# A change to a kernel

A Trainium2 kernel in raw Bass. Each change is traced through the code before it is run; then its result is given, and at the end why.

## The inputs

From the reference program:

~~~python
D_MODEL = 1024
BATCH = 1
SEQ = 256
DEPTH = 2
N_MIXERS = 4
NORM_EPS = 1e-6
Q_BLOCK = 128
ROPE_THETA = 10000.0
FFN_HIDDEN = -(-(8 * D_MODEL // 3) // 256) * 256
HEAD_DIM = 64
NSA_HEADS = D_MODEL // HEAD_DIM
NSA_GROUPS = 4
NSA_CMP_STRIDE = 16
NSA_CMP_LEN = 2 * NSA_CMP_STRIDE
NSA_CMP_HIDDEN = 4 * HEAD_DIM
NSA_SEL_LEN = 64
NSA_N_SEL = 16
NSA_N_LOCAL = 2
NSA_WINDOW = 512
NSA_IN = NSA_HEADS * HEAD_DIM + 6 * NSA_GROUPS * HEAD_DIM + 3 * NSA_HEADS
MLA_HEADS = D_MODEL // 64
MLA_Q_LORA = 3 * D_MODEL // 8
MLA_KV_LORA = D_MODEL // 4
MLA_NOPE = 64
MLA_ROPE = 32
MLA_V = 64
MLA_IN = MLA_Q_LORA + MLA_KV_LORA + MLA_ROPE
RET_HEADS = D_MODEL // 256
RET_QK = 256
RET_V = 2 * RET_QK
RET_CHUNK = 128
RET_IN = 2 * RET_HEADS * RET_QK + 2 * RET_HEADS * RET_V
SSD_INNER = 2 * D_MODEL
SSD_HEADDIM = 64
SSD_HEADS = SSD_INNER // SSD_HEADDIM
SSD_GROUPS = 4
SSD_STATE = 128
SSD_CONV = 4
SSD_CHUNK = 128
SSD_CONV_CH = SSD_INNER + 2 * SSD_GROUPS * SSD_STATE
~~~

The reference program's inputs, by name, type and shape:

~~~text
x: float32 [1, 256, 1024]
c: float32 [1, 1024]
positions: int32 [1, 256]
ada_w: float32 [2, 1024, 6144]
ada_b: float32 [2, 6144]
norm_mix: float32 [2, 1024]
norm_ffn: float32 [2, 1024]
ffn_w_in: float32 [2, 1024, 5632]
ffn_w_out: float32 [2, 2816, 1024]
nsa_w_in: float32 [1, 1024, 2608]
nsa_q_norm: float32 [1, 64]
nsa_k_norm: float32 [1, 3, 64]
nsa_cmp_pe: float32 [1, 2, 32, 64]
nsa_cmp_w1: float32 [1, 2, 2048, 256]
nsa_cmp_w2: float32 [1, 2, 256, 64]
nsa_w_out: float32 [1, 1024, 1024]
mla_w_in: float32 [1, 1024, 672]
mla_q_a_norm: float32 [1, 384]
mla_kv_a_norm: float32 [1, 256]
mla_w_q_b: float32 [1, 384, 1536]
mla_w_kv_b: float32 [1, 256, 2048]
mla_q_norm: float32 [1, 96]
mla_k_norm: float32 [1, 96]
mla_w_out: float32 [1, 1024, 1024]
ret_w_in: float32 [0, 1024, 6144]
ret_gn_w: float32 [0, 2048]
ret_w_out: float32 [0, 2048, 1024]
ssd_w_in: float32 [0, 1024, 5152]
ssd_conv_w: float32 [0, 4, 3072]
ssd_conv_b: float32 [0, 3072]
ssd_dt_bias: float32 [0, 32]
ssd_a_log: float32 [0, 32]
ssd_d: float32 [0, 32]
ssd_norm: float32 [0, 2048]
ssd_w_out: float32 [0, 2048, 1024]
~~~

## The kernel

This version passes the check below. Parts that the changes do not touch are left out, as marked.

~~~python
from contextlib import ExitStack
import numpy as np
import concourse.bass as bass
from concourse import mybir
F32 = mybir.dt.float32
F32R = mybir.dt.float32r
BF16 = mybir.dt.bfloat16
I32 = mybir.dt.int32
ACT = mybir.ActivationFunctionType
ALU = mybir.AluOpType
X = mybir.AxisListType.X
P = 128
S = 256
T = S // P
D = 1024
KD = D // P
# ... lines 17 to 20 left out
H = 16
DH = 64
G = 4
R = H // G
STRIDE = 16
CLEN = 32
NCMP = S // STRIDE - 1
# ... lines 28 to 31 left out
QL, KVL, ROT, NOPE = 384, 256, 32, 64
DQ = NOPE + ROT
QU = R * DQ
MLA_IN = QL + KVL + ROT
FH = 2816
HU = 256
FU = FH // HU
FK = FH // P
NSEG = 12
RING = 4
# ... lines 42 to 52 left out
OUT0 = GATE0 + 2
UP0 = OUT0 + 8
DOWN0 = UP0 + 4 * FU
IN1 = DOWN0 + FK
INB1 = IN1 + 4
KVB1 = INB1 + 2
QB1 = KVB1 + 4
OUT1 = QB1 + 8
UP1 = OUT1 + 8
DOWN1 = UP1 + 4 * FU
END = DOWN1 + FK
NSA_UNITS = {KVC0: 1024, KVS0: 1536, KVW0: 2048, QA0: 0, QB0: 512}
UNIT_EMPTIED = ["act"] * 8 + ["dve"] * (2 + FU + 2) + ["act"] * 10 + ["dve"] * (2 + FU + 2)
U_KVC, U_KVS, U_KVW, U_CMPK, U_QA, U_CMPV, U_QB, U_GATE = range(8)
U_OUT0, U_UP0 = 8, 10
U_DOWN0 = U_UP0 + FU
# ... lines 69 to 71 left out
U_OUT1 = U_QB1 + 4
U_UP1 = U_OUT1 + 2
U_DOWN1 = U_UP1 + FU
# ... lines 75 to 78 left out
T_H0 = _batches(4, "st")
T_KVC = _batches(2, "act")
T_SC = _batches(1, "act")
T_K = _batches(4, "act")
# ... lines 83 to 87 left out
T_HF0 = _batches(4, "st")
T_HID0 = _batches(FU, "st")
T_H1 = _batches(4, "st")
T_CQ = _batches(3, "st")
# ... lines 92 to 95 left out
T_HF1 = _batches(4, "st")
T_HID1 = _batches(FU, "st")
def count_before(owners, n, who):
    return sum(o == who for o in owners[:n])
def stationary_number(batch):
    return count_before(TP_EMPTIED, batch, "st")
def trunk(nc, x_in, c_in, positions, ada_w, ada_b, norm_mix, norm_ffn, ffn_w_in, ffn_w_out,
# ... lines 103 to 106 left out
    with ctx:
        def sb(name, shape, dt, stack=ctx):
            return stack.enter_context(nc.sbuf_tensor(name, shape, dt))
        def sem(name):
            return ctx.enter_context(nc.semaphore(name))
# ... lines 112 to 117 left out
        st_hi = sb("st_hi", [P, KD, S], F32R)
        st_lo = sb("st_lo", [P, KD, S], F32R)
        gate_rows = sb("gate_rows", [P, 2, D], F32)
        scratch = sb("scratch", [P, 2 * D], F32)
        tfull = sb("tfull", [P, 2, 512], F32)
# ... lines 123 to 128 left out
        gain_cols = sb("gain_cols", [P, 4, KD], F32)
        ada_cols = sb("ada_cols", [P, NSEG, KD], F32)
        scale_cols = sb("scale_cols", [P, 4, KD], F32)
# ... lines 132 to 134 left out
        lat_gains = sb("lat_gains", [P, 5], F32)
# ... lines 136 to 142 left out
        stat = sb("stat", [P, 8, 32], F32)
# ... lines 144 to 147 left out
        lin = [ctx.enter_context(nc.psum_tensor(f"lin{n}", [P, 512], F32)) for n in range(4)]
        tp = [ctx.enter_context(nc.psum_tensor(f"tp{n}", [P, 512], F32)) for n in range(2)]
        sc = [ctx.enter_context(nc.psum_tensor(f"sc{n}", [P, 512], F32)) for n in range(2)]
        score = [sc[0], sc[1], lin[2], lin[3]]
        CMP_BANKS = [lin[2], lin[3], lin[0], lin[1]]
# ... lines 153 to 188 left out
            q1_t = sb("q1_t", [P, H, S], F32, mla)
            k1_t = sb("k1_t", [P, H, S], F32, mla)
# ... lines 191 to 203 left out
        landed = [sem(f"landed{n}") for n in range(RING)]
        hi_ready = sem("hi_ready")
        lo_ready = sem("lo_ready")
        slot_used = sem("slot_used")
        unit_empty_act = sem("unit_empty_act")
        unit_empty_dve = sem("unit_empty_dve")
        unit_empty = {"act": unit_empty_act, "dve": unit_empty_dve}
        tp_filled = sem("tp_filled")
# ... lines 212 to 218 stand in the diff
        ada_bias = [sem(f"ada_bias{n}") for n in range(2)]
        ada_used = sem("ada_used")
        acc_zero = sem("acc_zero")
        acc_dve = sem("acc_dve")
        acc_pool = sem("acc_pool")
        ada_red = sem("ada_red")
# ... lines 225 to 230 stand in the diff
        cond_ready = sem("cond_ready")
# ... lines 232 to 236 left out
        resid = sem("resid")
# ... lines 238 to 409 left out
        def _(pool):
            steps = [0]
            def link(ins):
                steps[0] += 1
                ins.then_inc(pool_step, 1)
                pool.wait_ge(pool_step, steps[0])
# ... lines 416 to 448 left out
            for seg in range(2, NSEG):
# ... lines 450 to 454 left out
                for kt in range(KD):
# ... lines 456 to 460 left out
                    add = nc.gpsimd.tensor_tensor(acc, acc, chunk, ALU.add)
# ... lines 462 to 465 left out
            for u in (0, 2):
                pool.wait_ge(q_scaled, u + 1)
                v = q_tok[:, :, QU * u:QU * u + QU].rearrange("p t (h d) -> p t h d", h=R)
                link(rotate(nc.gpsimd, link, scratch[:, 512:1024], v[:, :, :, NOPE:DQ], R, q_factors))
                pool.sem_inc(q_rotated, 1)
        @block.scalar
# ... lines 472 to 477 stand in the diff
                act.wait_ge(act_step, steps[0])
            def high(s, i=None, landed_at=None):
                if s % 2 == 0:
                    b = s // 2
                    act.wait_ge(landed[b % RING], LANDED[b] if landed_at is None else landed_at)
                if s >= RING or i is not None:
                    act.wait_ge(slot_used, at(i, s - RING + 1, 8))
                nc.scalar.activation(part_of(w_hi, s), raw_part(s), ACT.Copy).then_inc(hi_ready, 1)
            def high_to(n):
                while made[0] < n:
                    high(made[0])
# ... lines 489 to 506 stand in the diff
            def attention(n_items, item0, tp0, prob_b, prob_tb):
                for n in range(n_items + 2):
                    if n < n_items:
# ... lines 510 to 512 left out
                        if n >= 3:
                            act.wait_ge(tp_filled, tp0 + n - 2)
                        for t in range(T):
                            w = (t + 1) * P
                            c0 = t * P
                            e = nc.scalar.activation(
                                prob_b[:, n % 3, c0:c0 + w], score[n % 4][:, c0:c0 + w], ACT.Exp,
                                bias=nmax[:, n % 4, t:t + 1],
# ... lines 521 to 527 left out
            def feed_forward(up, down, unit0, tp0):
                def unit(u, i=None):
                    for q in range(4):
                        s = up + 4 * u + 4 + q
                        b = s // 2
                        if q == 2 and (u > 0 or i is not None):
                            batch = tp0 + u - 1
                            act.wait_ge(tp_filled, at(i, batch + 1, 2))
                            nc.scalar.activation(hid_hi[:, bass.ds(at(i, (u - 1) * 512, 1024), 512)],
                                                 tp[batch % 2][:], ACT.Copy).then_inc(st_high, 1)
                        stride = 32
                        if i is not None or s < down:
                            lv = at(i, LANDED[b], stride)
                        else:
                            lv = LANDED[b]
                        high(s, i, lv)
                    act.wait_ge(slot_used, at(i, up + 4 * u + 4, 8))
                    for t in range(T):
                        nc.scalar.activation(silu_a[:, u % 2, t, :], lin[2 * ((unit0 + u) % 2) + t][:, 0:HU],
                                             ACT.Silu).then_inc(silu_ready, 1)
                unit(0)
                with act.Fori(0, (FU - 3) // 2) as i:
                    unit(1, i)
                    unit(2, i)
                unit(FU - 2)
                unit(FU - 1)
# ... lines 554 to 560 stand in the diff
            act.wait_ge(cond_landed, 32)
            nc.scalar.activation(cond[:], cond[:], ACT.Silu).then_inc(cond_ready, 1)
# ... lines 563 to 574 stand in the diff
                for t in range(T):
                    ev = nc.scalar.activation(dst[:, t, c0:c0 + n], lin[2 * (unit % 2) + t][:, 0:n], ACT.Copy)
                ev.then_inc(unit_empty_act, 1)
            def blocks_high(b):
                act.wait_ge(a_full, b + 1)
                nc.scalar.activation(a_hi[:].rearrange("p m c -> p (m c)"), scratch[:], ACT.Copy).then_inc(a_high, 1)
            def compressed_hidden(b, unit, s_end):
                high_to(s_end + 4)
# ... lines 583 to 588 stand in the diff
            for b in range(2):
                act.wait_ge(tp_filled, T_KVC + b + 1)
                nc.scalar.activation(kv_t[:, b, :], tp[(T_KVC + b) % 2][:], ACT.Copy).then_inc(tp_empty_act, 1)
                act.wait_ge(tp_empty_act, b + 1)
                for odd in range(2):
                    src = kv_t[64 * odd:64 * odd + 64, b, :].rearrange("p (j s) -> p j s", j=2)
                    act.dma_start(z[0:64, b, odd::2, :], src).then_inc(z_done, 16)
                    act.dma_start(z[64:128, b, odd::2, 0:S - 1], src[:, :, 1:S]).then_inc(z_done, 16)
# ... lines 597 to 609 left out
            for b in range(2):
                for m in range(2):
                    batch = T_K + 2 * b + m
# ... lines 613 to 619 left out
            for t in range(T):
                act.wait_ge(cmp_maxed, t + 1)
                nc.scalar.activation(tfull[:, t, :], tfull[:, t, :], ACT.Exp).then_inc(cmp_exped, 1)
            for t in range(T):
                act.wait_ge(tp_filled, T_PC + t + 1)
                nc.scalar.activation(probc_t[:, t, :], tp[(T_PC + t) % 2][:], ACT.Copy).then_inc(tp_empty_act, 1)
# ... lines 626 to 639 stand in the diff
                unit_done(s_end)
# ... lines 641 to 645 left out
            act.wait_ge(unit_empty_act, count_before(UNIT_EMPTIED, U_IN1 + 2, "act"))
            for n, (c0, w) in enumerate(((0, QL), (QL, KVL), (QL + KVL, ROT))):
                for t in range(T):
                    at0 = (2 * n + t) * QL if n < 2 else 4 * QL + t * ROT
                    nc.scalar.activation(scratch[:, at0:at0 + w],
# ... lines 651 to 657 stand in the diff
                unit_done(KVB1 + u + 1)
# ... lines 659 to 665 left out
            def heads_copied(batch, j, dst, which):
                act.wait_ge(tp_filled, batch + 1)
                nc.scalar.activation(dst[0:DQ, 2 * j:2 * j + 2, :].rearrange("p h s -> p (h s)"),
                                     tp[batch % 2][0:DQ, :], ACT.Copy,
                                     scale=qk_gain_cols[0:DQ, which:which + 1]).then_inc(tp_empty_act, 1)
            for u in range(4):
                high_to(QB1 + 2 * u + 2 + 4)
                unit_done(QB1 + 2 * u + 2)
                for t in range(T):
                    bank = lin[2 * ((U_QB1 + u) % 2) + t][:, 0:QU]
# ... lines 676 to 686 left out
            act.wait_ge(tp_filled, T_P1)
# ... lines 688 to 697 stand in the diff
            steps = [0]
            made = [0]
            counts = {"scaled": 0, "st": 0, "root": 0, "squares": 0, "resid": 0, "red": 0, "item": 0,
                      "step": 0}
            def link(ins):
                steps[0] += 1
                ins.then_inc(dve_step, 1)
                dve.wait_ge(dve_step, steps[0])
# ... lines 706 to 709 left out
            def low_to(n):
                while made[0] < n:
                    low(made[0])
                    made[0] += 1
            def reciprocal_roots(n, widths):
# ... lines 715 to 725 left out
                for _ in range(3):
                    link(nc.vector.scalar_tensor_tensor(a, y, -0.5, y, ALU.mult, ALU.mult))
# ... lines 728 to 761 stand in the diff
                nc.vector.tensor_tensor(lo, tp[batch % 2][:], hi.bitcast(F32), ALU.subtract).then_inc(st_ready, 1)
            def ada_columns(seg):
                counts["red"] += 1
                dve.wait_ge(ada_red, seg + 1)
                nc.vector.tensor_copy(ada_cols[:, seg, :], sc[seg % 2][:, 0:KD]).then_inc(ada_out, 1)
            def ada_row(seg, row):
                dve.wait_ge(ada_red, seg + 1)
                nc.vector.tensor_copy(gate_rows[:, row, 0:512], sc[0][:])
                nc.vector.tensor_copy(gate_rows[:, row, 512:D], sc[1][:]).then_inc(ada_out, 1)
            def modulation(norm, scale_seg):
# ... lines 772 to 794 stand in the diff
                link(nc.vector.tensor_tensor(squares_buf, src, src, ALU.mult))
                return nc.vector.tensor_reduce(stat[:, 0, n_cols:n_cols + groups], squares_buf, X, ALU.add)
            def attention(n_items, tp0, prob_tb, emit_step, finish_step=lambda k: None,
                          before=lambda n: None):
                for n in range(n_items + R + 3):
                    before(n)
                    if n < n_items:
# ... lines 802 to 804 left out
                        bank = score[n % 4]
# ... lines 806 to 808 left out
                    if 2 <= n < n_items + 2 and TP_EMPTIED[tp0 + n - 2] == "dve":
                        b = tp0 + n - 2
                        dve.wait_ge(tp_filled, b + 1)
                        nc.vector.tensor_copy(prob_tb[:, (n - 2) % 2, 0:3 * P],
                                              tp[b % 2][:, 0:3 * P]).then_inc(tp_empty_dve, 1)
                    if n >= 2 * R and n % R == 0:
                        emit_step(n // R - 2)
                    if n >= 2 * R + 2 and n % R == 2:
                        finish_step(n // R - 2)
            def feed_forward(up, down, unit0, tp0, at_end=()):
                st0 = counts["st"]
                def unit(u, i=None):
                    for q in range(4):
                        s = up + 4 * u + 4 + q
                        if q == 2 and (u > 0 or i is not None):
                            batch = tp0 + u - 1
                            dve.wait_ge(st_high, at(i, st0 + u, 2))
                            cols = bass.ds(at(i, (u - 1) * 512, 1024), 512)
                            nc.vector.tensor_tensor(hid_lo[:, cols], tp[batch % 2][:],
                                                    hid_hi[:, cols].bitcast(F32),
                                                    ALU.subtract).then_inc(st_ready, 1)
                        low(s, i)
                    for t in range(T):
                        dve.wait_ge(silu_ready, at(i, silu0 + T * u + t + 1, 2 * T))
                        ins = nc.vector.tensor_tensor(hid[:, u % 2, t, :], silu_a[:, u % 2, t, :],
                                                      lin[2 * ((unit0 + u) % 2) + t][:, HU:2 * HU], ALU.mult)
                    ins.then_inc(unit_empty_dve, 1)
                silu0 = counts["silu"] if "silu" in counts else 0
                unit(0)
                with dve.Fori(0, (FU - 3) // 2) as i:
                    unit(1, i)
                    unit(2, i)
                for seg in at_end:
                    ada_columns(seg)
                unit(FU - 2)
                unit(FU - 1)
                counts["silu"] = silu0 + T * FU
                made[0] = down + 4
                low_to(down + 5)
                counts["st"] = st0 + FU - 1
                low_from_tp(tp0 + FU - 1, hid_hi[:, (FU - 1) * 512:FU * 512], hid_lo[:, (FU - 1) * 512:FU * 512])
# ... lines 850 to 857 left out
            for bits in (7, 8, 8):
                scale = 2.0 ** (bits - 1 - np.floor(np.log2(left)))
# ... lines 860 to 885 left out
            for a in range(2 * KD):
                seg, kt = divmod(a, KD)
# ... lines 888 to 890 left out
                dve.wait_ge(landed[b % RING], 16 * (b // RING + 1))
                if a > 0:
                    dve.wait_ge(ada_used, a)
                nc.vector.scalar_tensor_tensor(ada_acc[:, seg, :], raw_half(a), cond[:, kt:kt + 1],
                                               ada_acc[:, seg, :], ALU.mult, ALU.add).then_inc(ada_used, 1)
            dve.wait_ge(small_in, N_SMALL)
            link(nc.vector.tensor_scalar(nsa_gains[:, 0:1], nsa_gains[:, 0:1], float(DH ** -0.5), None, ALU.mult))
            normalise_x()
# ... lines 899 to 906 stand in the diff
                    sq = qsq[:, t * 256:(t + 1) * 256].rearrange("p (g d) -> p g d", g=G)
                    link(group_norm(src, t * G, G, DH, sq))
                reciprocal_roots(T * G, [(T * G, DH)])
                for t in range(T):
                    for u in range(2):
                        src = proj[:, t, c0:c0 + G * DH].rearrange("p (g d) -> p g d", g=G)
                        dst = kdup_o[:, b, t * 512:(t + 1) * 512].rearrange("p (g u d) -> p g u d", g=G, u=2)
# ... lines 914 to 939 left out
            def normed_queries(half_of):
# ... lines 941 to 946 left out
                for t in range(T):
                    src = proj[:, t, c0:c0 + D // 2].rearrange("p (h d) -> p h d", d=DH)
# ... lines 949 to 956 left out
            blocks(0)
            blocks_low()
            low_to(16)
            dve.wait_ge(unit_empty_act, 3)
            normed_keys(1, 2048)
            low_to(18)
            blocks(1)
            low_to(20)
            blocks_low()
            low_to(24)
            dve.wait_ge(unit_empty_act, 5)
            normed_queries(0)
            low_to(28)
            low_to(30)
            dve.wait_ge(unit_empty_act, 7)
            normed_queries(1)
            nc.vector.memset(k_odd[0:64], 0.0)
# ... lines 974 to 988 left out
            dve.wait_ge(tp_filled, T_KC + 1)
            for u in range(2):
                half_p = slice(64 * u, 64 * u + 64)
                ins = nc.vector.tensor_scalar(kc_t[half_p, u].rearrange("p g c -> p (g c)"),
                                              tp[T_KC % 2][half_p, 0:P], nsa_gains[half_p, 1:2], None, ALU.mult)
            ins.then_inc(tp_empty_dve, 1)
            ada_row(2, 0)
            ada_columns(3)
            for t in range(T):
                dve.wait_ge(cmp_scored, t + 1)
                s4 = lin[t][:].rearrange("p (h c) -> p h c", c=CP)
                mx = cstat[:, t, :]
# ... lines 1001 to 1060 left out
            def odd_heads(u):
                batch = T_Q1 + 2 * u + 1
                dve.wait_ge(tp_filled, batch + 1)
                nc.vector.tensor_scalar(q1_t[0:DQ, R * u + 2:R * u + 4, :].rearrange("p h s -> p (h s)"),
                                        tp[batch % 2][0:DQ, :], qk_gain_cols[0:DQ, 0:1], None,
                                        ALU.mult).then_inc(tp_empty_dve, 1)
            def output_low(batch0):
                for m in range(4):
                    low_from_tp(batch0 + m, st_hi[:, 2 * m:2 * m + 2, :].rearrange("p k s -> p (k s)"),
# ... lines 1070 to 1098 stand in the diff
            reciprocal_roots(6, [(2, QL), (2, KVL), (2, ROT)])
            for n, (c0, w) in enumerate(((0, QL), (QL, KVL), (QL + KVL, ROT))):
                for t in range(T):
# ... lines 1102 to 1110 stand in the diff
            link(nc.vector.tensor_scalar(qk_gain_cols[:, 0:1], qk_gain_cols[:, 0:1], float(DQ ** -0.5), None,
                                         ALU.mult))
# ... lines 1113 to 1170 left out
            def output_weights(n):
                if n % R == 1 and n < H:
                    low_to(OUT1 + n // R + 1)
# ... lines 1174 to 1190 stand in the diff
            def three(bank, a_h, a_l, w_h, w_l, first, last):
                nc.tensor.matmul(bank, a_h, w_h, start=first, stop=False)
                nc.tensor.matmul(bank, a_h, w_l, start=False, stop=False)
                return nc.tensor.matmul(bank, a_l, w_h, start=False, stop=last)
            def wait_unit(unit, i=None):
# ... lines 1196 to 1198 left out
                pe.wait_ge(unit_empty[who], at(i, count_before(UNIT_EMPTIED, unit - 1, who), 2))
# ... lines 1200 to 1253 left out
            def reduce_columns(seg):
                wait_acc(seg)
                for k in range(KD):
                    ins = nc.tensor.matmul(sc[seg % 2][:, k:k + 1], ada_acc[:, seg % 2, k * P:(k + 1) * P],
                                           ones[:, 0:1], start=True, stop=True)
                ins.then_inc(ada_red, 1)
            def reduce_row(seg):
                wait_acc(seg)
                for n in range(2):
                    ins = nc.tensor.matmul(sc[n][:], ones[:], ada_acc[:, seg % 2, 512 * n:512 * n + 512],
                                           start=True, stop=True)
                ins.then_inc(ada_red, 1)
            def attention(n_items, item0, tp0, step0, q_of, k_of, v_of, prob_b, prob_tb,
                          before=lambda n: None):
                for n in range(n_items + 3):
# ... lines 1269 to 1284 left out
                    if n >= 3:
# ... lines 1286 to 1290 left out
                        bank = lin[step % 2]
# ... lines 1292 to 1295 left out
                        nc.tensor.matmul(bank[:, lo:lo + DH], pt[:, P:2 * P], v_of(i, 0), start=True, stop=False)
                        ins = nc.tensor.matmul(bank[:, lo:lo + DH], pt[:, 2 * P:3 * P], v_of(i, 1),
                                               start=False, stop=True)
                        if r == R - 1:
                            ins.then_inc(pv_done, 1)
            def feed_forward(up, down, unit0, tp0, tp_h, up_reduce=(), down_reduce=lambda: None):
                st_h, hid0 = stationary_number(tp_h), stationary_number(tp0)
                def one(u, i=None):
                    wait_unit(unit0 + u, i)
                    for q in range(4):
                        s = up + 4 * u + q
                        pe.wait_ge(lo_ready, at(i, s + 1, 8))
                        for j in range(2):
                            k = 2 * q + j
                            if j == 0 and u == 0 and i is None:
                                pe.wait_ge(st_ready, st_h + q + 1)
# ... lines 1312 to 1318 left out
                def hidden(u, i=None):
                    batch = tp0 + u
# ... lines 1321 to 1327 left out
                    ins.then_inc(tp_filled, 1)
                one(0)
                with pe.Fori(0, (FU - 3) // 2) as i:
                    one(1, i)
                    one(2, i)
                for seg in up_reduce:
                    reduce_columns(seg)
                one(FU - 2)
# ... lines 1336 to 1356 stand in the diff
            transposed_x(T_H0)
# ... lines 1358 to 1367 left out
            for b in range(2):
                c0 = 1024 + 256 * b
                transposes(T_KVC + b, [proj[:, t, c0 + P * j:c0 + P * (j + 1)] for j in range(2) for t in range(T)])
            unit(U_KVW, KVW0, FOUR, 512, stationary)
            compress(0, U_CMPK, CMPK0)
            unit(U_QA, QA0, FOUR, 512, stationary)
            compress(1, U_CMPV, CMPV0)
            unit(U_QB, QB0, FOUR, 512, stationary)
            pe.wait_ge(unit_empty_act, 6)
            transposes(T_SC, [tfull[:, 0, j * P:(j + 1) * P] for j in range(4)])
            unit(U_GATE, GATE0, [[0, 1, 2, 3], [4, 5, 6, 7]], 48, stationary)
            pe.wait_ge(*emptied(T_SC))
            for b in range(2):
                for k in range(2):
                    ins = nc.tensor.matmul(sc[0][:, b * DH:(b + 1) * DH],
                                           sc_t[:, (2 * b + k) * P:(2 * b + k + 1) * P], w2[:, b, k, :],
# ... lines 1384 to 1390 left out
            for part in range(2):
                next_tokens()
                for m in range(2 * part, 2 * part + 2):
                    transposes(T_Q + m, [proj[:, t, k * P:(k + 1) * P] for k in (2 * m, 2 * m + 1)
                                         for t in range(T)])
            next_tokens()
            transposes(T_KC, [scratch[:, 2 * DH:4 * DH]])
            reduce_row(2)
            reduce_columns(3)
            pe.wait_ge(*emptied(T_KC))
            for t in range(T):
                nc.tensor.matmul(lin[t][:].rearrange("p (u c) -> p u c", u=2), ident_b[:],
                                 cmp_mask[:, t, :].unsqueeze(1).broadcast_to([P, 2, H // 2 * CP]),
# ... lines 1404 to 1441 left out
                return proj[:, t, c0:c0 + DH]
# ... lines 1443 to 1452 stand in the diff
                reduce_columns(9)
            feed_forward(UP0, DOWN0, U_UP0, T_HID0, T_HF0, (6, 7), gate_and_shift)
            transposed_x(T_H1)
            unit(U_IN1, IN1, FOUR, 512, stationary, st_wait(stationary_number(T_H1)))
            unit(U_IN1 + 1, INB1, [[0, 1, 2, 3], [4, 5, 6, 7]], 160, stationary)
            reduce_columns(10)
            xn[0] += 1
            pe.wait_ge(xn_ready, xn[0])
            transposes(T_CQ, [proj1[:, t, k * P:(k + 1) * P] for k in (3, 4) for t in range(T)])
            transposes(T_CQ + 1, [proj1[:, t, k * P:(k + 1) * P] for k in (0, 1) for t in range(T)])
            transposes(T_CQ + 2, [proj1[:, t, 2 * P:3 * P] for t in range(T)])
            pe.wait_ge(*emptied(T_CQ))
            for u in range(4):
                unit(U_KVB1 + u, KVB1 + u, [[3, 4]], 512, stationary)
            pe.wait_ge(*emptied(T_CQ + 2))
# ... lines 1468 to 1484 left out
            pe.wait_ge(ada_out, 11)
            attention(H, 2 * H, T_P1, 8,
                      lambda n, t: q1_t[:, n, t * P:(t + 1) * P],
                      lambda n, tiles: k1_t[:, n, 0:tiles * P],
                      lambda n, t: v_tok[:, t, n, :], prob1, prob1_t)
# ... lines 1490 to 1497 stand in the diff
        'nsa_w_in', 'nsa_q_norm', 'nsa_k_norm', 'nsa_cmp_pe', 'nsa_cmp_w1', 'nsa_cmp_w2', 'nsa_w_out',
# ... lines 1499 to 1514 left out
~~~

## The check

Each version is built for the chip and then run in the instruction-level simulator with its race detector on. The run must end, and the outputs must be finite and agree with the reference within bounds. A version can fail by a data race, a semaphore race, a deadlock, NaN or inf, wrong values, a read of memory that it has not written, or a refusal by the build. The simulator fills memory that was never written with NaN and refuses most reads of bytes that still belong to an earlier tile.

## Change 1, to the kernel above

~~~diff
--- before.py
+++ after.py
@@ -212,7 +212,6 @@
         tp_empty_act = sem("tp_empty_act")
         tp_empty_dve = sem("tp_empty_dve")
         tp_empty = {"act": tp_empty_act, "dve": tp_empty_dve}
-        t_scaled = sem("t_scaled")
         st_high = sem("st_high")
         st_ready = sem("st_ready")
         ada_landed = [sem(f"ada_landed{n}") for n in range(ARING)]
@@ -225,6 +224,8 @@
         ada_out = sem("ada_out")
         consts = sem("consts")
         inv_ready = sem("inv_ready")
+        half_done = sem("half_done")
+        scales_ready = sem("scales_ready")
         squares = sem("squares")
         xn_ready = sem("xn_ready")
         cond_landed = sem("cond_landed")
@@ -472,6 +473,7 @@
         def _(act):
             steps = [0]
             made = [0]
+            scaled_count = [0]
             def link(ins):
                 steps[0] += 1
                 ins.then_inc(act_step, 1)
@@ -489,18 +491,38 @@
                     made[0] += 1
             def unit_done(s_end):
                 act.wait_ge(slot_used, s_end)
-            def squares_of_x(update):
+            def squares_of_x(k, n):
                 for t in range(T):
-                    if update == 0:
+                    if k == 0:
                         act.wait_ge(x_in_done, 16)
                     else:
-                        act.wait_ge(resid, update)
-                    nc.scalar.activation(scratch[:, t * D:(t + 1) * D], x[:, t, :], ACT.Square,
-                                         accum_out=stat[:, 0, t:t + 1]).then_inc(squares, 1)
-            def high_from_tfull(k0, nk, n_scaled):
-                act.wait_ge(t_scaled, n_scaled + 1)
-                nc.scalar.activation(st_hi[:, k0:k0 + nk, :], tfull[:, n_scaled % 2, 0:nk * S].rearrange(
+                        act.wait_ge(resid, 4 * (k - 1) + 2 * n + t + 1)
+                    nc.scalar.activation(scratch[:, (2 * n + t) * 512:(2 * n + t + 1) * 512],
+                                         x[:, t, 512 * n:512 * n + 512], ACT.Square,
+                                         accum_out=stat[:, 0, 2 * n + t:2 * n + t + 1]).then_inc(squares, 1)
+            def scaled_high(batch, k0, nk, scale, shift=None):
+                m = stationary_number(batch)
+                parity = scaled_count[0] % 2
+                scaled_count[0] += 1
+                act.wait_ge(tp_filled, batch + 1)
+                if m >= 2:
+                    act.wait_ge(st_ready, m - 1)
+                for k in range(nk):
+                    src = tp[batch % 2][:, k * S:(k + 1) * S]
+                    dst = tfull[:, parity, k * S:(k + 1) * S]
+                    if shift is None:
+                        ins = nc.scalar.activation(dst, src, ACT.Copy, scale=scale[:, k:k + 1])
+                    else:
+                        ins = nc.scalar.activation(dst, src, ACT.Identity, scale=scale[:, k:k + 1],
+                                                   bias=shift[:, k:k + 1])
+                link(ins)
+                nc.scalar.activation(st_hi[:, k0:k0 + nk, :], tfull[:, parity, 0:nk * S].rearrange(
                     "p (k s) -> p k s", k=nk), ACT.Copy).then_inc(st_high, 1)
+            def modulated(norm, batch0, shift_seg):
+                act.wait_ge(scales_ready, norm + 1)
+                for m in range(4):
+                    scaled_high(batch0 + m, 2 * m, 2, scale_cols[:, norm, 2 * m:2 * m + 2],
+                                ada_cols[:, shift_seg, 2 * m:2 * m + 2])
             def high_from_tp(batch, dst):
                 act.wait_ge(tp_filled, batch + 1)
                 nc.scalar.activation(dst, tp[batch % 2][:], ACT.Copy).then_inc(st_high, 1)
@@ -554,7 +576,7 @@
                 made[0] = down + 4
                 high_to(down + 5)
                 high_from_tp(tp0 + FU - 1, hid_hi[:, (FU - 1) * 512:FU * 512])
-                high_to(min(down + FK + 4, END))
+                high_to(down + FK)
             with nc.allow_non_contiguous_dma(reason="vectors laid out over partitions"):
                 act.dma_start(cond[:], c_in[0].rearrange("(k p) -> p k", p=P)).then_inc(cond_landed, 16)
                 act.dma_start(pos_i[:], positions[0].rearrange("(t p) -> p t", p=P)).then_inc(cond_landed, 16)
@@ -563,12 +585,12 @@
             with nc.allow_non_contiguous_dma(reason="vectors laid out over partitions"):
                 for dst, src in smalls:
                     act.dma_start(dst, src).then_inc(small_in, 16)
-            squares_of_x(0)
+            squares_of_x(0, 0)
+            squares_of_x(0, 1)
             act.wait_ge(trig_arg, 2)
             nc.scalar.activation(cs[:].rearrange("p a t n -> p (a t n)"),
                                  trig[:, 0:2, :].rearrange("p a n -> p (a n)"), ACT.Sin).then_inc(trig_done, 1)
-            for m in range(4):
-                high_from_tfull(2 * m, 2, m)
+            modulated(0, T_H0, 0)
             def empty_unit(unit, s_end, dst, c0, n):
                 high_to(s_end + 4)
                 unit_done(s_end)
@@ -583,6 +605,11 @@
                 unit_done(s_end)
                 nc.scalar.activation(tfull[:, 0, b * CH:(b + 1) * CH], lin[2 * (unit % 2)][:, 0:CH],
                                      ACT.Silu).then_inc(unit_empty_act, 1)
+            def before_norm(s, k):
+                high_to(s + 2)
+                squares_of_x(k, 0)
+                high_to(s + 4)
+                squares_of_x(k, 1)
             high_to(4)
             empty_unit(U_KVC, KVC0 + 4, proj, 1024, 512)
             empty_unit(U_KVS, KVS0 + 4, proj, 1536, 512)
@@ -626,14 +653,11 @@
             attention(2 * H, 0, T_P0, prob, prob_t)
             for m in range(4):
                 high_from_tp(T_O0 + m, st_hi[:, 2 * m:2 * m + 2, :].rearrange("p k s -> p (k s)"))
-            high_to(OUT0 + 8 + 4)
-            squares_of_x(4)
-            for m in range(4):
-                high_from_tfull(2 * m, 2, 4 + m)
+            before_norm(OUT0 + 8, 1)
+            modulated(1, T_HF0, 3)
             feed_forward(UP0, DOWN0, U_UP0, T_HID0)
-            squares_of_x(8)
-            for m in range(4):
-                high_from_tfull(2 * m, 2, 8 + m)
+            before_norm(DOWN0 + FK, 2)
+            modulated(2, T_H1, 6)
             for u in range(2):
                 s_end = (INB1, KVB1)[u]
                 high_to(s_end + 4)
@@ -651,7 +675,7 @@
                                          proj1[:, t, c0:c0 + w], ACT.Square,
                                          accum_out=stat[:, 0, 2 * n + t:2 * n + t + 1]).then_inc(squares, 1)
             for m, (k0, nk) in enumerate(((3, 2), (0, 2), (2, 1))):
-                high_from_tfull(k0, nk, 12 + m)
+                scaled_high(T_CQ + m, k0, nk, lat_gains[:, k0:k0 + nk])
             sq_view = scratch[:].rearrange("p (t h d) -> p t h d", t=T, h=H)
             for u in range(4):
                 high_to(KVB1 + u + 1 + 4)
@@ -688,10 +712,8 @@
             attention(H, 2 * H, T_P1, prob1, prob1_t)
             for m in range(4):
                 high_from_tp(T_O1 + m, st_hi[:, 2 * m:2 * m + 2, :].rearrange("p k s -> p (k s)"))
-            high_to(OUT1 + 8 + 4)
-            squares_of_x(12)
-            for m in range(4):
-                high_from_tfull(2 * m, 2, 15 + m)
+            before_norm(OUT1 + 8, 3)
+            modulated(3, T_HF1, 9)
             feed_forward(UP1, DOWN1, U_UP1, T_HID1)
         @block.vector
         def _(dve):
@@ -728,34 +750,27 @@
                     link(nc.vector.tensor_tensor(a, a, v, ALU.mult))
                     link(nc.vector.scalar_tensor_tensor(y, a, 1.5, y, ALU.add, ALU.mult))
             def normalise_x():
-                counts["squares"] += T
+                counts["squares"] += 2 * T
                 dve.wait_ge(squares, counts["squares"])
+                link(nc.vector.tensor_tensor(stat[:, 0, 0:T], stat[:, 0, 0:T], stat[:, 0, T:2 * T], ALU.add))
                 reciprocal_roots(T, [(T, D)])
                 for t in range(T):
                     nc.vector.tensor_scalar(scratch[:, t * D:(t + 1) * D], x[:, t, :], stat[:, 3, t:t + 1],
                                             None, ALU.mult).then_inc(xn_ready, 1)
-            def scale_and_split(batch, k0, nk, scale, shift):
+            def scaled_low(k0, nk):
                 m = counts["scaled"]
                 counts["scaled"] += 1
-                dve.wait_ge(tp_filled, batch + 1)
-                for k in range(nk):
-                    src = tp[batch % 2][:, k * S:(k + 1) * S]
-                    dst = tfull[:, m % 2, k * S:(k + 1) * S]
-                    if shift is None:
-                        ins = nc.vector.tensor_scalar(dst, src, scale[:, k:k + 1], None, ALU.mult)
-                    else:
-                        ins = nc.vector.tensor_scalar(dst, src, scale[:, k:k + 1], shift[:, k:k + 1],
-                                                      ALU.mult, ALU.add)
-                ins.then_inc(t_scaled, 1)
                 counts["st"] += 1
                 dve.wait_ge(st_high, counts["st"])
                 nc.vector.tensor_tensor(
                     st_lo[:, k0:k0 + nk, :], tfull[:, m % 2, 0:nk * S].rearrange("p (k s) -> p k s", k=nk),
                     st_hi[:, k0:k0 + nk, :].bitcast(F32), ALU.subtract).then_inc(st_ready, 1)
-            def modulated(norm, batch0, shift_seg):
+            def modulated(s):
+                low_to(s + 2)
                 for m in range(4):
-                    scale_and_split(batch0 + m, 2 * m, 2, scale_cols[:, norm, 2 * m:2 * m + 2],
-                                    ada_cols[:, shift_seg, 2 * m:2 * m + 2])
+                    scaled_low(2 * m, 2)
+                    if m < 2:
+                        low_to(s + 3 + m)
             def low_from_tp(batch, hi, lo, i=None):
                 counts["st"] += 1
                 dve.wait_ge(st_high, at(i, counts["st"], 2))
@@ -772,23 +787,18 @@
                 dve.wait_ge(ada_out, scale_seg + 1)
                 link(nc.vector.tensor_scalar(scale_cols[:, norm, :], ada_cols[:, scale_seg, :], 1.0, None,
                                              ALU.add))
-                link(nc.vector.tensor_tensor(scale_cols[:, norm, :], scale_cols[:, norm, :],
-                                             gain_cols[:, norm, :], ALU.mult))
-            def update_x(unit, s_end, row, n):
-                dve.wait_ge(slot_used, s_end)
+                nc.vector.tensor_tensor(scale_cols[:, norm, :], scale_cols[:, norm, :],
+                                        gain_cols[:, norm, :], ALU.mult).then_inc(scales_ready, 1)
+            def update_x(unit, row, n):
                 for t in range(T):
-                    bank = lin[2 * (unit % 2) + t]
                     tmp = scratch[:, (2 * n + t) * 512:(2 * n + t + 1) * 512]
-                    xs = x[:, t, 512 * n:512 * n + 512]
-                    ins = nc.vector.tensor_tensor(tmp, bank[:], gate_rows[:, row, 512 * n:512 * n + 512],
-                                                  ALU.mult)
+                    ins = nc.vector.tensor_tensor(tmp, lin[2 * (unit % 2) + t][:],
+                                                  gate_rows[:, row, 512 * n:512 * n + 512], ALU.mult)
                     if t == T - 1:
                         ins.then_inc(unit_empty_dve, 1)
+                        dve.wait_ge(unit_empty_dve, count_before(UNIT_EMPTIED, unit + 1, "dve"))
                     else:
                         link(ins)
-                dve.wait_ge(unit_empty_dve, count_before(UNIT_EMPTIED, unit + 1, "dve"))
-                for t in range(T):
-                    tmp = scratch[:, (2 * n + t) * 512:(2 * n + t + 1) * 512]
                     xs = x[:, t, 512 * n:512 * n + 512]
                     nc.vector.tensor_tensor(xs, xs, tmp, ALU.add).then_inc(resid, 1)
             def group_norm(src, n_cols, groups, width, squares_buf):
@@ -899,8 +909,7 @@
             ada_columns(0)
             ada_columns(1)
             modulation(0, 1)
-            modulated(0, T_H0, 0)
-            low_to(4)
+            modulated(0)
             def normed_keys(b, c0):
                 for t in range(T):
                     src = proj[:, t, c0:c0 + G * DH].rearrange("p (g d) -> p g d", g=G)
@@ -1070,29 +1079,33 @@
                                 st_lo[:, 2 * m:2 * m + 2, :].rearrange("p k s -> p (k s)"))
             output_low(T_O0)
             low_to(OUT0 + 8)
-            update_x(U_OUT0, OUT0 + 4, 0, 0)
-            low_to(OUT0 + 12)
-            update_x(U_OUT0 + 1, OUT0 + 8, 0, 1)
             ada_columns(4)
+            modulation(1, 4)
+            dve.wait_ge(slot_used, OUT0 + 4)
+            update_x(U_OUT0, 0, 0)
             ada_row(5, 1)
+            low_to(OUT0 + 11)
+            dve.wait_ge(slot_used, OUT0 + 8)
+            update_x(U_OUT0 + 1, 0, 1)
             normalise_x()
-            modulation(1, 4)
-            modulated(1, T_HF0, 3)
+            modulated(UP0)
             feed_forward(UP0, DOWN0, U_UP0, T_HID0, (6, 7))
             low_to(DOWN0 + 20)
             ada_row(8, 0)
             ada_columns(9)
-            low_to(DOWN0 + FK + 4)
-            for n in range(2):
-                update_x(U_DOWN0 + n, DOWN0 + FK, 1, n)
+            low_to(DOWN0 + FK)
+            modulation(2, 7)
+            dve.wait_ge(half_done, 1)
+            update_x(U_DOWN0, 1, 0)
+            low_to(DOWN0 + FK + 2)
+            dve.wait_ge(slot_used, DOWN0 + FK)
+            update_x(U_DOWN0 + 1, 1, 1)
             normalise_x()
-            modulation(2, 7)
+            modulated(IN1)
             nc.vector.memset(q1_t[DQ:P], 0.0)
-            modulated(2, T_H1, 6)
-            low_to(IN1 + 4)
-            nc.vector.memset(k1_t[DQ:P], 0.0)
             low_to(KVB1)
             ada_columns(10)
+            nc.vector.memset(k1_t[DQ:P], 0.0)
             low_to(KVB1 + 4)
             counts["squares"] += 6
             dve.wait_ge(squares, counts["squares"])
@@ -1102,9 +1115,9 @@
                     src = proj1[:, t, c0:c0 + w]
                     ins = nc.vector.tensor_scalar(src, src, stat[:, 3, 2 * n + t:2 * n + t + 1], None, ALU.mult)
             ins.then_inc(xn_ready, 1)
-            scale_and_split(T_CQ, 3, 2, lat_gains[:, 3:5], None)
-            scale_and_split(T_CQ + 1, 0, 2, lat_gains[:, 0:2], None)
-            scale_and_split(T_CQ + 2, 2, 1, lat_gains[:, 2:3], None)
+            scaled_low(3, 2)
+            scaled_low(0, 2)
+            scaled_low(2, 1)
             sin, cos = cs[:, 0], cs[:, 1]
             hw = ROT // 2
             dve.wait_ge(trig_done, 1)
@@ -1174,17 +1187,21 @@
             attention(H, T_P1, prob1_t, mla_step, before=output_weights)
             output_low(T_O1)
             low_to(OUT1 + 8)
-            update_x(U_OUT1, OUT1 + 4, 0, 0)
-            low_to(OUT1 + 12)
-            update_x(U_OUT1 + 1, OUT1 + 8, 0, 1)
+            modulation(3, 10)
+            dve.wait_ge(slot_used, OUT1 + 4)
+            update_x(U_OUT1, 0, 0)
             ada_row(11, 1)
+            low_to(OUT1 + 11)
+            dve.wait_ge(slot_used, OUT1 + 8)
+            update_x(U_OUT1 + 1, 0, 1)
             normalise_x()
-            modulation(3, 10)
-            modulated(3, T_HF1, 9)
+            modulated(UP1)
             feed_forward(UP1, DOWN1, U_UP1, T_HID1)
             low_to(END)
-            for n in range(2):
-                update_x(U_DOWN1 + n, END, 1, n)
+            dve.wait_ge(half_done, 2)
+            update_x(U_DOWN1, 1, 0)
+            dve.wait_ge(slot_used, END)
+            update_x(U_DOWN1 + 1, 1, 1)
         @block.tensor
         def _(pe):
             xn = [0]
@@ -1336,21 +1353,30 @@
                 one(FU - 1)
                 for n in range(2):
                     wait_unit(unit0 + FU + n)
-                for k in range(FK):
-                    s = down + k
-                    pe.wait_ge(lo_ready, s + 1)
-                    pe.wait_ge(st_ready, hid0 + k // 2 + 1)
+                def down_product(k, ns):
                     for t in range(T):
                         c0 = k * S + t * P
-                        for n in range(2):
+                        for n in ns:
+                            s = down + k
                             ins = three(lin[2 * ((unit0 + FU + n) % 2) + t][:], hid_hi[:, c0:c0 + P],
                                         hid_lo[:, c0:c0 + P], w_hi[:, s % RING, 512 * n:512 * n + 512],
                                         w_lo[:, s % RING, 512 * n:512 * n + 512], k == 0, k == FK - 1)
-                    ins.then_inc(slot_used, 1)
+                    return ins
+                for k in range(FK - RING):
+                    pe.wait_ge(lo_ready, down + k + 1)
+                    pe.wait_ge(st_ready, hid0 + k // 2 + 1)
+                    down_product(k, range(2)).then_inc(slot_used, 1)
                     if k == 1:
                         hidden(FU - 1)
                     if k == 16:
                         down_reduce()
+                for k in range(FK - RING, FK):
+                    pe.wait_ge(lo_ready, down + k + 1)
+                    pe.wait_ge(st_ready, hid0 + k // 2 + 1)
+                    ins = down_product(k, [0])
+                ins.then_inc(half_done, 1)
+                for k in range(FK - RING, FK):
+                    down_product(k, [1]).then_inc(slot_used, 1)
             pe.wait_ge(consts, 1)
             reduce_columns(0)
             reduce_columns(1)
@@ -1443,10 +1469,10 @@
             attention(2 * H, 0, T_P0, 0, nsa_q, nsa_k, nsa_v, prob, prob_t, compressed_values)
             pe.wait_ge(o_steps, 8)
             transposed_o(T_O0, o0)
+            reduce_columns(4)
             unit(U_OUT0, OUT0, FOUR, 512, stationary, st_wait(stationary_number(T_O0)))
+            reduce_row(5)
             unit(U_OUT0 + 1, OUT0 + 4, FOUR, 512, stationary)
-            reduce_columns(4)
-            reduce_row(5)
             transposed_x(T_HF0)
             def gate_and_shift():
                 reduce_row(8)
@@ -1490,8 +1516,8 @@
             pe.wait_ge(pv_empty, 8 + 4)
             transposed_o(T_O1, o1)
             unit(U_OUT1, OUT1, FOUR, 512, stationary, st_wait(stationary_number(T_O1)))
+            reduce_row(11)
             unit(U_OUT1 + 1, OUT1 + 4, FOUR, 512, stationary)
-            reduce_row(11)
             transposed_x(T_HF1)
             feed_forward(UP1, DOWN1, U_UP1, T_HID1, T_HF1)
 _INS = ['x', 'c', 'positions', 'ada_w', 'ada_b', 'norm_mix', 'norm_ffn', 'ffn_w_in', 'ffn_w_out',
~~~

### Trace

1. The hunks in order.
 - Semaphores: `t_scaled` goes; `half_done` and `scales_ready` come.
 - ACT prologue: `scaled_count` is added.
 - ACT helpers: `squares_of_x(k, n)` works on halves of `x`, `scratch` and `stat[:, 0, 0:4]`. `scaled_high` reads `tp`, writes `tfull` and then `st_hi`. `modulated` waits on `scales_ready`.
 - ACT `feed_forward` ends at `high_to(down + FK)`.
 - ACT start: two squares halves, the Sin, `modulated(0, T_H0, 0)`.
 - `before_norm` interleaves `high` with the squares, at three places; `scaled_high` serves T_CQ.
 - DVE: `normalise_x` adds two partial sums. `scaled_low` replaces the scaling. `modulated(s)` interleaves `low_to`. `modulation` increments `scales_ready`. `update_x` loses its slot wait and does multiply and add per `t`.
 - DVE start: `modulated(0)` replaces `modulated(0, T_H0, 0)` and `low_to(4)`.
 - DVE layer tails are reordered around `update_x`, `modulation` and `ada_row`.
 - PE: the down projection splits its last four `k` by `n`; `reduce_columns(4)`, `reduce_row(5)` and `reduce_row(11)` move earlier.

2. Squares. ACT writes `stat` columns 2n+t: n=0 gives 0,1 and n=1 gives 2,3. DVE adds `stat[:, 0, 0:T]` and `stat[:, 0, T:2 * T]`, so each t gets both halves, and `link` makes the sum visible before `reciprocal_roots`. Counts: 4 after k=0, 8, 12, then 6 for the latents gives 18, and 22 at k=3; ACT makes the same numbers. This agrees.

3. `update_x` against the early squares. Does ACT overwrite a `scratch` quarter still in use? For k=1, n=0, t=0 ACT waits `resid` 1, which the add that reads `scratch[0:512]` gives. DVE next writes 512:1024, which is disjoint. The last is n=1, t=1: resid 4, quarter 3. For t=1 the multiply is waited for through `unit_empty_dve` before the add. Closed.

4. Operands of `scaled_high`. `scale_cols` and `ada_cols` come from DVE; `modulation` waits `ada_out` at scale_seg+1 (2, 5, 8, 11), which covers shift segments 0, 3, 6, 9, and then increments `scales_ready`. `lat_gains` has no direct `small_in` wait on ACT, but DVE's `dve.wait_ge(small_in, N_SMALL)` precedes `scales_ready`, which ACT has waited for. ACT may read PSUM, and the output in `tfull` is SBUF. The `link(ins)` orders the copy into `st_hi` after the scaling.

5. `tfull` parity. ACT and DVE both count 0..3, 4..7, 8..11, 12..14, 15..18. Batch m waits `st_ready` at m-1, so the batch two before has been subtracted. The buffer reuse is safe, but this wait is a new edge from ACT to DVE: formerly ACT waited only `t_scaled`. Its first trips have to be run.

6. First trips on ACT. The start is printed without a gap between the smalls and `high_to(4)`:
 `squares_of_x(0, 0)`, `squares_of_x(0, 1)`, the Sin, `modulated(0, T_H0, 0)`, the `def`s, `high_to(4)`.
 `made = [0]` on ACT, and no call of `high` stands before `modulated`. So `hi_ready` is 0 all through `modulated(0, T_H0, 0)`.
 T_H0 is the first of the `_batches` shown, and the first `transposed_x` uses it; its stationary numbers are 0, 1, 2, 3. For m=0 and m=1 ACT waits for `tp_filled` but not for `st_ready`, and `st_high` reaches 2. For m=2 ACT meets `act.wait_ge(st_ready, m - 1)`, that is `st_ready` ≥ 1.

7. First trips on DVE. After `modulation(0, 1)` comes `modulated(0)`, whose first line is `low_to(s + 2)` = `low_to(2)`. `made` is 0, so it calls `low(0)` and `low(1)`. Only after these does `scaled_low(0, 2)` give the first `st_ready`.
 What does `low(0)` need? Its body is left out. It makes the low part of slot 0, which is the raw part less `w_hi`; the same split is visible in `low_from_tp`, where the low part subtracts the high part after waiting for the ACT's increment. The bytes of `w_hi` slot 0 are first written by `high(0)`, whose signal is `hi_ready`. So `low(0)` has to wait for `hi_ready` ≥ 1.

8. Question: can another path raise `st_ready` or `hi_ready`? The printed `st_ready` increments are in DVE's own `scaled_low`, `low_from_tp` and hidden-unit code, all later on the DVE. `hi_ready` is raised in ACT's `high`, behind the m=2 wait on a strict FIFO engine, and the wait is in ACT's own program. The cycle is: ACT at m=2 waits for `st_ready` 1, DVE waits in `low(0)` for `hi_ready` 1, and ACT's `high(0)` stands after m=3. The old order had no cycle: DVE ran all four `scale_and_split` calls before `low_to(4)`.
 Should stationary numbering be nonzero at T_H0, the wait would be larger and equally unmet, so the result does not hang on that value.

9. Do later norms share the cycle? `before_norm(OUT0 + 8, 1)` makes highs up to OUT0+12 = UP0+4 before `modulated(1, ...)`. DVE's `modulated(UP0)` needs only UP0+2, then UP0+3 and UP0+4. No cycle there, and the same holds for IN1 and UP1. Only the first norm lacks highs.

10. Down projection. FK=22, RING=4: k=0..17 increment `slot_used` to down+18. `high(down+21)` needs down+18, so all of the last four slots can be filled while PE computes n=0 for k=18..21. ACT stops at `high_to(down + FK)`, which needs no more. U_DOWN0=21 puts n=0 in lin[2], lin[3] and n=1 in lin[0], lin[1]; DVE reads the first pair while PE writes the second, so banks differ. `half_done` sits on the last n=0 matmul, and the Trainium skill's TensorE page says matmuls complete in program order. Closed.

11. Moved reductions. `reduce_columns(4)` runs before U_OUT0. DVE's `low_to(OUT0 + 8)` needs `slot_used` OUT0+4, which U_OUT0 gives before `reduce_row(5)`, so `ada_columns(4)` can follow. DVE's `low_to(OUT0 + 11)` needs ACT's `high(OUT0+10)`, which waits for `resid` 2, already given. `wait_acc` and the DMA schedule are left out, so the supply of segment 4 is not judged.

12. Weighing. Steps 6 to 8 give a cycle that is met at the start, on every schedule, before any matmul with weights. The one unseen link is `low`'s wait for `hi_ready`, which its data need forces. Nothing found elsewhere comes earlier. The forecast is a deadlock: ACT stops at the third scaled batch of T_H0 and DVE stops in `low(0)`.

Verdict before the run: it deadlocks (chance of passing: 4 in 100).

### Result

The version deadlocked.

~~~text
DeadlockException: Deadlock detected!
simulate(): machine quiescent with 34 timeline(s) still parked — deadlock:
  core 0 I-2159: parked on SemWait { wait: SyncWait { sync_type: semaphore, id: 106, ant_name: Some("hi_ready"), wait_mode: sem_ge_imm, wait_value: Some(1), wait_reg: None }, receive_overhead_ns: 7 }
  core 0 I-3641: parked on SemWait { wait: SyncWait { sync_type: semaphore, id: 115, ant_name: Some("st_ready"), wait_mode: sem_ge_imm, wait_value: Some(1), wait_reg: None }, receive_overhead_ns: 29 }
[cut]
~~~

## Trying a fix

Steps 6 to 8 found this fault. The message parks one timeline on `hi_ready` at least 1 and another on `st_ready` at least 1; the first matches step 7's `low(0)`. A repair must put the first four highs ahead of `modulated(0, T_H0, 0)`.

~~~diff
--- before.py
+++ after.py
@@ -591,4 +591,5 @@
             nc.scalar.activation(cs[:].rearrange("p a t n -> p (a t n)"),
                                  trig[:, 0:2, :].rearrange("p a n -> p (a n)"), ACT.Sin).then_inc(trig_done, 1)
+            high_to(4)
             modulated(0, T_H0, 0)
             def empty_unit(unit, s_end, dst, c0, n):
@@ -611,5 +612,4 @@
                 high_to(s + 4)
                 squares_of_x(k, 1)
-            high_to(4)
             empty_unit(U_KVC, KVC0 + 4, proj, 1024, 512)
             empty_unit(U_KVS, KVS0 + 4, proj, 1536, 512)
~~~

The four highs need no `slot_used` and no `st_ready`, so `low_to(2)` and the two later lows of `modulated(0)` are served before ACT enters its scaled batches. The highs still wait for `landed`, whose DMAs likely depend on the ada halves that DVE consumes before `normalise_x`, with the squares and the Sin already issued. A left-out load dependency, or a race in the later interleaving that the deadlock hid, remains the risk. Both seem smaller than the chance of a pass. Chance of passing: 84 in 100.

The patched version passed the check.

In the simulator the check found no deadlock, race or wrong value in the patched version; it was not run on a chip. The patch cures the fault, and gives up ACT scaling T_H0 while the first `landed` waits are open. "must put the first four highs ahead" is false: two before m = 0 and one more before m = 3 would do. The `st_ready` wait may be PE's; `landed` ordering was guessed.

## Why change 1 failed

The deciding rule comes from the code: ACT and DVE each hold the increment that the other side needs behind their own wait. Slots 0 to 3 skip the `slot_used` wait, since `s >= RING` is false, so their highs can stand first. Before the change, ACT's `t_scaled` waits in the first norm depended on no `low` call. A chip would hang too; the Trainium skill's page on debugging hangs lists unsatisfiable semaphore waits as a cause.

The trace in hindsight. The forecast was right, and steps 6 to 8 decided it. Steps 6 and 8 are incomplete in one place: they pass over ACT's `tp_filled` wait at m = 2, where ACT may in fact have stopped while PE was the one parked on `st_ready`. The forecast is the same either way. Step 7 rested on the left-out body of `low`; the message and the pass bear it out. Step 11 left `wait_acc` and the DMA supply of segment 4 open. The failing run stopped before the code of steps 9 to 11; the patched version ran through it and passed, which agrees with them, though no run tested those hunks alone.

To carry over. When a change makes one engine wait for another's later product, or interleaves two production streams on one engine, run the first trip from zero counts and check that no awaited increment stands behind a wait that itself needs, directly or through another engine, something that the waiting engine issues only later. Later trips can be safe because work was made in advance that the first trip lacks.
